# A change to a kernel

A Trainium2 kernel in Tile. Each change is traced through the code before it is run; then its result is given, and at the end why.

## The inputs

From the reference program:

~~~python
D_MODEL = 1024
BATCH = 1
SEQ = 1024
DEPTH = 2
GRID_W = 64
CTX_LEN = 256
D_MIX = D_MODEL
D_RET = D_MIX // 2
D_RWKV = D_MIX - D_RET
HEAD_DIM = 64
N_RET_HEADS = D_RET // HEAD_DIM
N_RWKV_HEADS = D_RWKV // HEAD_DIM
RET_CHUNK = 128
LORA_W = 64
LORA_A = 64
SHIFT_K = 3
D_SHIFT = 3 * D_RWKV + LORA_W + LORA_A
D_IN = 4 * D_RET + D_SHIFT + D_RWKV
ROPE_BASE = 10000.0
NORM_EPS = 1e-6
RWKV_GN_EPS = 64e-5
IN_SPLITS = [D_RET, 2 * D_RET, 3 * D_RET, 4 * D_RET, 4 * D_RET + D_SHIFT]
RWKV_SPLITS = [D_RWKV, 2 * D_RWKV, 3 * D_RWKV, 3 * D_RWKV + LORA_W]
kernel_name = 'hymba_retention_rwkv7_prefix_dit'
_drawn_inputs = setup_inputs
def setup_inputs(seed: int = 0) -> dict:
    key = jax.random.key(seed)
    ks = jax.random.split(key, 24)
    f32 = jnp.float32
    nrm = lambda k, shape, s: jax.random.normal(k, shape, f32) * s
    x = nrm(ks[0], (BATCH, SEQ, D_MODEL), 1.0)
    c = nrm(ks[1], (BATCH, D_MODEL), 1.0)
    ctx = nrm(ks[2], (BATCH, CTX_LEN, D_MODEL), 1.0)
    c_ctx = nrm(ks[3], (D_MODEL,), 1.0)
    norm_w = 1.0 + nrm(ks[4], (DEPTH, D_MODEL), 0.05)
    w_mod = nrm(ks[5], (DEPTH, D_MODEL, 3 * D_MODEL), 0.5 * D_MODEL ** -0.5)
    b_mod = nrm(ks[6], (DEPTH, 3 * D_MODEL), 0.02)
    w_in = nrm(ks[7], (DEPTH, D_MODEL, D_IN), D_MODEL ** -0.5)
    base_lg = jnp.asarray(np.log(1.0 - 2.0 ** (-5.0 - np.arange(N_RET_HEADS))).astype(np.float32))
    ret_log_gamma = base_lg * jnp.exp(nrm(ks[8], (DEPTH, 2, N_RET_HEADS), 0.1))
    ret_norm_w = 1.0 + nrm(ks[9], (DEPTH, D_RET), 0.05)
    base_shift = jnp.array([0.25, 0.5, 0.25], f32)[:, None]
    rwkv_shift_w = base_shift + nrm(ks[10], (DEPTH, SHIFT_K, D_SHIFT), 0.1)
    rwkv_w0 = jnp.linspace(-4.0, 1.0, D_RWKV, dtype=f32) + nrm(ks[11], (DEPTH, 2, D_RWKV), 0.2)
    rwkv_w2 = nrm(ks[12], (DEPTH, 2, LORA_W, D_RWKV), 0.5 * LORA_W ** -0.5)
    rwkv_a0 = nrm(ks[13], (DEPTH, 2, D_RWKV), 0.1)
    rwkv_a2 = nrm(ks[14], (DEPTH, 2, LORA_A, D_RWKV), 0.5 * LORA_A ** -0.5)
    rwkv_k_k = 0.85 + nrm(ks[15], (DEPTH, D_RWKV), 0.05)
    rwkv_k_a = 1.0 + nrm(ks[16], (DEPTH, D_RWKV), 0.05)
    rwkv_r_k = nrm(ks[17], (DEPTH, N_RWKV_HEADS, HEAD_DIM), 0.1)
    rwkv_ln_w = 1.0 + nrm(ks[18], (DEPTH, D_RWKV), 0.05)
    rwkv_ln_b = nrm(ks[19], (DEPTH, D_RWKV), 0.02)
    w_out = nrm(ks[20], (DEPTH, D_MIX, D_MODEL), D_MIX ** -0.5)
    final_norm_w = 1.0 + nrm(ks[21], (D_MODEL,), 0.05)
    return {'x': x, 'c': c, 'ctx': ctx, 'c_ctx': c_ctx, 'norm_w': norm_w, 'w_mod': w_mod,
            'b_mod': b_mod, 'w_in': w_in, 'ret_log_gamma': ret_log_gamma, 'ret_norm_w': ret_norm_w,
            'rwkv_shift_w': rwkv_shift_w, 'rwkv_w0': rwkv_w0, 'rwkv_w2': rwkv_w2, 'rwkv_a0': rwkv_a0,
            'rwkv_a2': rwkv_a2, 'rwkv_k_k': rwkv_k_k, 'rwkv_k_a': rwkv_k_a, 'rwkv_r_k': rwkv_r_k,
            'rwkv_ln_w': rwkv_ln_w, 'rwkv_ln_b': rwkv_ln_b, 'w_out': w_out, 'final_norm_w': final_norm_w}
def setup_inputs(seed=0):
    import zlib
    import numpy as np
    out = dict(_drawn_inputs(seed))
    spreads = {}
    factors = {'ret_norm_w': 5.714,
     'rwkv_w2': 3.35,
     'rwkv_a0': 6.0,
     'rwkv_k_k': 4.043,
     'rwkv_k_a': 2.911,
     'rwkv_ln_w': 5.803,
     'rwkv_ln_b': 8.0}
    for name, (base, spread) in spreads.items():
        noise = np.random.default_rng([zlib.crc32(name.encode()), seed]).standard_normal(out[name].shape)
        drawn = base * np.exp(spread * noise) if base else spread * noise
        out[name] = __import__('jax').numpy.asarray(drawn.astype(out[name].dtype))
    for name, factor in factors.items():
        out[name] = (out[name] * factor).astype(out[name].dtype)
    return out
~~~

## The kernel

This version passes the check below. Parts that the changes do not touch are left out, as marked.

~~~python
import itertools
import math
from contextlib import ExitStack
import numpy as np
import concourse.bass as bass
import concourse.tile as tile
from concourse import mybir
from concourse._compat import with_exitstack
F32 = mybir.dt.float32
F32R = mybir.dt.float32r
F16 = mybir.dt.float16
AF = mybir.ActivationFunctionType
ALU = mybir.AluOpType
AX = mybir.AxisListType
PSUM = bass.MemoryType.PSUM
DRAM = bass.MemoryType.DRAM
D = 1024
SEQ = 1024
CTX = 256
TOK = SEQ + CTX
NT = TOK // 128
DEPTH = 2
DH = 64
HALF = 512
NP = 4
GRID_W = 64
EPS = 1e-6
GN_EPS = 64e-5
C2 = 0.5 * math.exp(-0.5)
COL_Q, COL_K, COL_V, COL_G = 0, 512, 1024, 1536
COL_RW = 2048
COL_LORA = COL_RW + 1536
COL_GW = COL_RW + 1664
CHUNKS = [(0, 256), (256, 768), (768, 1280)]
CONV = [(0, 256, 0, 256), (256, 512, 256, 514), (512, 768, 511, 769), (768, 1024, 767, 1025), (1024, 1280, 1022, 1280)]
R_SHIFT, R_W0, R_A0, R_KA, R_KK, R_RK, R_LNW, R_LNB, R_RET = 0, 39, 47, 55, 59, 63, 67, 71, 75
N_ROWS = 79
LIVE = 3
LOOK = 2
def shape_constants():
# ... lines 41 to 43 left out
    m1 = np.zeros((128, 2, 128), np.float32)
# ... lines 45 to 52 left out
        same = (i[:, None] // (2 * b)) == (i[None] // (2 * b))
# ... lines 54 to 62 left out
    j = np.arange(128, dtype=np.float32)
    rel = j[None, :] - j[:, None]
    c["c_rel"] = np.stack([np.maximum(rel, 0), np.maximum(-rel, 0), 1.0 * (rel >= 0), 1.0 * (rel <= 0)], 1).astype(np.float32)
    c["c_qd"] = np.broadcast_to(np.stack([j + 1, 128 - j])[None], (128, 2, 128)).astype(np.float32).copy()
    c["c_kd"] = np.stack([127 - j, j], 1).astype(np.float32)
    nf = 16
    inv = (10000.0 ** (-np.arange(nf, dtype=np.float32) / nf)).astype(np.float32)
    t = np.arange(SEQ)
    cos = np.zeros((128, SEQ), np.float32)
    sin = np.zeros((128, SEQ), np.float32)
    for ch in range(128):
        e = ch % 64
        pos = (t // GRID_W if e < 32 else t % GRID_W).astype(np.float32)
        ang = (pos * inv[e % 16]).astype(np.float32)
        cos[ch] = np.cos(ang)
        sin[ch] = np.sin(ang) * (-1.0 if (e % 32) < 16 else 1.0)
# ... lines 79 to 81 left out
CONST_SHAPES = {k: v.shape for k, v in shape_constants().items()}
@with_exitstack
def hybrid_kernel(ctx: ExitStack, tc: tile.TileContext, a: dict, out: bass.AP, dbg: dict | None = None):
    nc = tc.nc
    dbg = dbg or {}
    ctx.enter_context(nc.allow_non_contiguous_dma(reason="strided slices"))
    const = ctx.enter_context(tc.tile_pool(name="const", bufs=1))
    lay = ctx.enter_context(tc.tile_pool(name="lay", bufs=1))
    hp = ctx.enter_context(tc.tile_pool(name="hp", bufs=1))
    wp = ctx.enter_context(tc.tile_pool(name="wp", bufs=1))
    pre = ctx.enter_context(tc.tile_pool(name="pre", bufs=1))
    psb = {}
    bufs_scan = dict(pj=2, m=2, inv=2, sq=2)
    bufs_dense = dict(pj=4, ch=2, sq=2)
    def banks(kind):
        if psb.get("kind") != kind:
            if psb:
                psb["cm"].__exit__(None, None, None)
            psb["cm"] = tc.tile_pool(name="ps", bufs=1, space=PSUM)
            psb["pool"] = psb["cm"].__enter__()
            psb["kind"] = kind
    def bank(tag, name):
        n = (bufs_scan if psb["kind"] == "scan" else bufs_dense)[tag]
        return psb["pool"].tile([128, 512], F32, tag=tag, name=name, bufs=n)
    banks("dense")
    ctx.callback(lambda: psb["cm"].__exit__(None, None, None))
    dram = ctx.enter_context(tc.tile_pool(name="dram", bufs=1, space=DRAM))
    def pj(name="pj"):
        return bank("pj", name)
    def pch(name="pch"):
        return bank("ch", name)
    def psq(name="psq"):
        return bank("sq", name)
    load = nc.sync.dma_start
    def behind(ins, first):
        tc.add_manual_dep(ins.ins, first.ins.name, mybir.DependencyInfo(mybir.DependencyClass.NoSync, mybir.DependencyReason.DATA),
                          reason="the first product of a bank clears its written bits")
    def cload(name, shape, dt=F32):
        t = const.tile(shape, F32, name=name)
        load(t, a[name])
        return t
    ident = cload("c_id", [128, 128])
    m1mask = cload("c_m1", [128, 2, 128])
    bones = cload("c_bo", [128, 128])
    kdix = cload("c_kd", [128, 2])
    id16 = const.tile([128, 64], F16, name="id16")
    lvm = const.tile([128, 2, 6, 64], F16, name="lvm")
    with tc.tile_pool(name="ctmp", bufs=1) as ctmp:
        lv32 = ctmp.tile([128, 768], F32, name="lv32")
        load(lv32, a["c_lv"])
        nc.vector.tensor_copy(lvm.rearrange("p d n t -> p (d n t)"), lv32)
        nc.vector.tensor_copy(id16[0:64], ident[0:64, 0:64])
        nc.vector.tensor_copy(id16[64:128], ident[64:128, 64:128])
    mhalf = const.tile([128, 1], F32, name="mhalf")
    nc.vector.memset(mhalf, -0.5)
    ones = const.tile([128, 64], F32, name="ones")
    nc.vector.memset(ones, 1.0)
    rowf = const.tile([128, 1], F32, name="rowf")
    nc.vector.memset(rowf, 1.0)
    nc.vector.memset(rowf[0:64], -0.5)
    bones2 = const.tile([128, 2], F32, name="bones2")
    nc.vector.tensor_copy(bones2, bones[:, 0:128:64])
    ring = {}
    at = {}
    def make_rings(sp):
        ring["cs"] = [sp.tile([128, 2, 2, 66], F32, name=f"cs{n}") for n in range(2)]
        ring["hi"] = [sp.tile([128, 2, 2, 128], F16, name=f"hib{n}") for n in range(2)]
        ring["wz"] = [sp.tile([128, 2, 2, 128], F32, name=f"wz{n}") for n in range(2)]
        for nm in ring:
            for t in ring[nm]:
                nc.gpsimd.memset(t, 0.0)
            at[nm] = 0
        at["lane"] = 0
    def turn(key):
        at[key] += 1
        return ring[key][(at[key] - 1) % len(ring[key])]
    def dscr(shape, name):
        return dram.tile(shape, F32, name=name)
# ... lines 160 to 166 left out
    def pow_mhalf(dst, src):
        n = 1
        for s in src.shape[1:]:
            n *= s
        m = mhalf
        if len(src.shape) == 2:
            b = m.to_broadcast([128, src.shape[1]])
        else:
            b = m.unsqueeze(2).to_broadcast([128, src.shape[1], src.shape[2]])
        nc.gpsimd.tensor_tensor(dst, src, b, ALU.pow)
    def adaln(pool):
        crow = pool.tile([16, 128], F32, name="crow")
        for k in range(8):
            load(crow[2 * k:2 * k + 1, :], a["c"][0:1, 128 * k:128 * k + 128])
            load(crow[2 * k + 1:2 * k + 2, :], a["c_ctx"][128 * k:128 * k + 128].unsqueeze(0))
        p = pj("pcT")
        nc.tensor.transpose(p[:, 0:16], crow, ident[0:16, 0:16])
        th = pool.tile([128, 16], F32, name="cth")
        nc.scalar.activation(th, p[:, 0:16], AF.Tanh, scale=0.5)
        sl = pool.tile([128, 16], F32, name="csl")
        nc.vector.scalar_tensor_tensor(sl, th, 1.0, p[:, 0:16], ALU.add, ALU.mult)
        nc.vector.tensor_scalar(sl, sl, 0.5, None, ALU.mult)
        for l in range(DEPTH):
            for half in range(2):
                c0 = half * 1536
                pt = [pj(f"pmod{n}") for n in range(3)]
                for k in range(8):
                    wm = pool.tile([128, 1536], F32, tag="wm", name="wm", bufs=3)
# ... lines 195 to 198 left out
                bm = pool.tile([2, 1536], F32, tag="bm", name="bm", bufs=2)
                load(bm, a["b_mod"][l:l + 1, c0:c0 + 1536].to_broadcast([2, 1536]))
                ms = pool.tile([2, 1536], F32, tag="ms", name="ms", bufs=2)
# ... lines 202 to 205 left out
    with tc.tile_pool(name="ada", bufs=1) as apool:
        adaln(apool)
    def w_block(src, c0, n=128):
        halves = []
        for hf in range(2):
            hi = wp.tile([128, 4, 128], F32R, tag="whi", name="whi", bufs=3)
            lo = wp.tile([128, 4, 128], F32R, tag="wlo", name="wlo", bufs=3)
            for qt in range(2):
                ks = slice(2 * qt, 2 * qt + 2)
                r0 = 512 * hf + 256 * qt
                raw = wp.tile([128, 2, 128], F32, tag="wraw", name="wraw", bufs=2)
                load(raw, src[r0:r0 + 256, c0:c0 + 128].rearrange("(k p) n -> p k n", p=128))
                nc.scalar.copy(hi[:, ks], raw)
                nc.gpsimd.tensor_tensor(lo[:, ks], raw, hi[:, ks].bitcast(F32), ALU.subtract)
            halves.append((hi, lo))
        return halves
    for l in range(DEPTH):
# ... lines 223 to 225 left out
        prow = lay.tile([N_ROWS, 128], F32, tag="prow", name="prow")
# ... lines 227 to 235 left out
        prm = lay.tile([128, N_ROWS], F32, tag="prm", name="prm")
        nc.vector.tensor_copy(prm, pp[:, 0:N_ROWS])
        hprm = lay.tile([128, 24], F32, tag="hprm", name="hprm")
        nc.vector.tensor_scalar(hprm[:, 0:20], prm[:, R_W0:R_W0 + 20], 0.5, None, ALU.mult)
        nc.vector.tensor_scalar(hprm[:, 20:24], prm[:, R_RET:R_RET + 4], 0.5, None, ALU.mult)
        ka2 = lay.tile([128, 4], F32, tag="ka2", name="ka2")
        nc.vector.tensor_scalar(ka2, prm[:, R_KA:R_KA + 4], -0.5, 1.0, ALU.mult, ALU.add)
        def shw(i, b):
            return prm[:, R_SHIFT + 13 * i + b:R_SHIFT + 13 * i + b + 1]
        def pcol(r, p):
            return prm[:, r + p:r + p + 1]
        def hw0(d, p):
            return hprm[:, 4 * d + p:4 * d + p + 1]
        def ha0(d, p):
            return hprm[:, 8 + 4 * d + p:8 + 4 * d + p + 1]
        def hka(p):
            return hprm[:, 16 + p:17 + p]
        def hret(p):
            return hprm[:, 20 + p:21 + p]
        h_hi = hp.tile([128, 8, TOK], F32R, tag="hhi", name="h_hi")
        h_lo = hp.tile([128, 8, TOK], F32R, tag="hlo", name="h_lo")
        with tc.tile_pool(name="ln", bufs=1) as ln:
            nwb = ln.tile([128, D], F32, name="nwb")
            load(nwb, a["norm_w"][l:l + 1, :].to_broadcast([128, D]))
            mods = {}
            for i, s in ((1, "c"), (0, "l")):
                shb = ln.tile([128, D], F32, name=f"shb{s}")
                scb = ln.tile([128, D], F32, name=f"scb{s}")
                load(shb, mod_d[l][i:i + 1, 0:D].to_broadcast([128, D]))
                load(scb, mod_d[l][i:i + 1, D:2 * D].to_broadcast([128, D]))
                nc.vector.scalar_tensor_tensor(scb, scb, 1.0, nwb, ALU.add, ALU.mult)
                mods[s] = (shb, scb)
            for tb in range(NT):
# ... lines 269 to 274 left out
                xt = ln.tile([128, D], F32, tag="xt", name="xt", bufs=2)
                load(xt, src)
                junk = ln.tile([128, D], F32, tag="junk", name="junk", bufs=2)
                ss = ln.tile([128, 1], F32, tag="ss", name="ss", bufs=3)
                nc.scalar.activation(junk, xt, AF.Square, accum_out=ss)
                rs = ln.tile([128, 1], F32, tag="rs", name="rs", bufs=3)
                nc.vector.tensor_scalar(ss, ss, 1.0 / D, EPS, ALU.mult, ALU.add)
                pow_mhalf(rs, ss)
                shb, scb = mods["c" if tb < 2 else "l"]
                hn = ln.tile([128, D], F32, tag="hn", name="hn", bufs=2)
                nc.vector.scalar_tensor_tensor(hn, xt, rs, scb, ALU.mult, ALU.mult)
                nc.vector.tensor_tensor(hn, hn, shb, ALU.add)
                for q in range(2):
                    p = pj("ptr")
                    for k in range(4):
                        kk = 4 * q + k
                        nc.tensor.transpose(p[:, 128 * k:128 * k + 128], hn[:, 128 * kk:128 * kk + 128], ident)
                    pv = p.rearrange("p (k t) -> p k t", k=4)
                    dh = h_hi[:, 4 * q:4 * q + 4, 128 * tb:128 * tb + 128]
                    nc.scalar.copy(dh, pv)
                    nc.vector.tensor_tensor(h_lo[:, 4 * q:4 * q + 4, 128 * tb:128 * tb + 128], pv,
                                            dh.bitcast(F32), ALU.subtract)
        def project(*args):
            for _ in project_steps(*args):
                pass
        def project_steps(c0, pieces, sink):
            halves = w_block(w_in, c0)
            for piece in pieces:
                t0, t1 = piece[0], piece[1]
                m0, m1 = piece[2:] if len(piece) == 4 else (t0, t1)
                p = pj("pproj")
                n = m1 - m0
                for hf in range(2):
                    hi, lo = halves[hf]
                    for k in range(4):
                        kk = 4 * hf + k
                        first, stop = kk == 0, kk == 7
                        nc.tensor.matmul(p[:, 0:n], hi[:, k, :], h_hi[:, kk, m0:m1], start=first, stop=False)
                        nc.tensor.matmul(p[:, 0:n], hi[:, k, :], h_lo[:, kk, m0:m1], start=False, stop=False)
                        nc.tensor.matmul(p[:, 0:n], lo[:, k, :], h_hi[:, kk, m0:m1], start=False, stop=stop)
                sink(p, m0, t0, t1)
                yield
        def conv(dst, p, m0, t0, t1, b):
            o, n = t0 - m0, t1 - t0
            a0 = 1 if t0 in (0, CTX) else 0
            a1 = 1 if t1 in (CTX, TOK) else 0
            nc.scalar.activation(dst, p[:, o:o + n], AF.Copy, scale=shw(1, b))
            nc.vector.scalar_tensor_tensor(dst[:, a0:n], p[:, o - 1 + a0:o + n - 1], shw(0, b), dst[:, a0:n], ALU.mult, ALU.add)
            nc.vector.scalar_tensor_tensor(dst[:, 0:n - a1], p[:, o + 1:o + n + 1 - a1], shw(2, b), dst[:, 0:n - a1],
                                           ALU.mult, ALU.add)
        def gate_sink(dst, pool):
            def sink(p, m0, t0, t1):
                n = t1 - t0
                th = pool.tile([128, 512], F32, tag="gth", name="gth", bufs=1)
                nc.scalar.activation(th[:, 0:n], p[:, 0:n], AF.Tanh, scale=0.5)
                nc.vector.scalar_tensor_tensor(dst[:, t0:t1], th[:, 0:n], 1.0, p[:, 0:n], ALU.add, ALU.mult)
            return sink
        out_tiles = list(range(2, NT)) if last else list(range(NT))
        def retention(rp, rpool, lgb, lgc, dmask, cs, sn, sbp):
            qt = rpool.tile([128, TOK], F32, tag="qt", name="qt")
            kt = pre.tile([128, TOK], F32, tag="pk", name="kt")
            vch = rpool.tile([128, TOK], F32, tag="vch", name="vch")
            vt = rpool.tile([128, NT, 128], F32, tag="vtk", name="vtk")
            gt = rpool.tile([128, TOK], F32, tag="gt", name="gt")
            def cp_sink(dst, scale):
                def sink(p, m0, t0, t1):
                    nc.scalar.activation(dst[:, t0:t1], p[:, 0:t1 - t0], AF.Copy, scale=scale)
                return sink
            def rope(x):
                for g in range(2):
                    sl = slice(CTX + 512 * g, CTX + 512 * g + 512)
                    tl = slice(512 * g, 512 * g + 512)
                    sw = rpool.tile([128, 512], F32, tag="rsw", name="rsw", bufs=1)
                    nc.vector.stream_shuffle(sw, x[:, sl], [(i + 16) % 32 for i in range(32)])
                    nc.gpsimd.tensor_tensor(sw, sw, sn[:, tl], ALU.mult)
                    nc.vector.tensor_tensor(x[:, sl], x[:, sl], cs[:, tl], ALU.mult)
                    nc.vector.tensor_tensor(x[:, sl], x[:, sl], sw, ALU.add)
# ... lines 352 to 363 left out
            qd = rpool.tile([128, 2, 128], F32, tag="qd", name="qd")
            kd = rpool.tile([128, 2, 2], F32, tag="kd", name="kd")
            cd = rpool.tile([128, 2], F32, tag="cd", name="cd")
# ... lines 367 to 372 left out
            for j in range(NT):
                pk = pch("pkt")
                nc.tensor.transpose(pk[:, 0:128], kt[:, 128 * j:128 * j + 128], ident)
                kk = rpool.tile([128, 2, 128], F32, tag="kkd", name="kkd", bufs=2)
# ... lines 377 to 385 left out
                incs = rpool.tile([128, 2, 64], F32, tag="incs", name="incs", bufs=NT)
# ... lines 387 to 403 left out
            for g in range(0, len(out_tiles), 2):
                js = out_tiles[g:g + 2]
                ob = rpool.tile([128, 2, 128], F32, tag="ob", name="ob", bufs=2)
                po = psq("po")
                for n, j in enumerate(js):
                    sl = slice(128 * j, 128 * j + 128)
                    qds = rpool.tile([128, 2, 128], F32, tag="qds", name="qds", bufs=2)
                    nc.gpsimd.tensor_tensor(qds, qt[:, sl].unsqueeze(1).to_broadcast([128, 2, 128]), qd, ALU.mult)
                    sm = rpool.tile([128, 256], F32, tag="smk", name="smk", bufs=2)
# ... lines 413 to 431 left out
                sq = rpool.tile([128, 4, 64], F32, tag="rsq", name="rsq", bufs=2)
                nc.scalar.activation(sq.rearrange("p g c -> p (g c)"), po[:, 0:256], AF.Square)
                st = rpool.tile([128, 4], F32, tag="rst", name="rst", bufs=2)
                nc.vector.tensor_reduce(st, sq, AX.X, ALU.add)
                nc.vector.tensor_scalar(st, st, 1.0 / DH, EPS, ALU.mult, ALU.add)
                rr = rpool.tile([128, 4], F32, tag="rrr", name="rrr", bufs=2)
# ... lines 438 to 443 left out
                mx = rpool.tile([128, 256], F32, tag="rmx", name="rmx", bufs=2)
# ... lines 445 to 447 left out
        with tc.tile_pool(name="ret", bufs=1) as rpool:
            inc_t = {}
            lgb = rpool.tile([128, 16], F32, name="lgb")
            load(lgb, a["ret_log_gamma"][l].rearrange("d h -> (d h)").unsqueeze(0).to_broadcast([128, 16]))
            lgc = rpool.tile([128, 8], F32, name="lgc")
            for h in range(2):
                nc.vector.tensor_copy(lgc[64 * h:64 * h + 64, :], lgb[64 * h:64 * h + 64, h:16:2])
            qdix = rpool.tile([128, 2, 128], F32, name="qdix")
            load(qdix, a["c_qd"])
            rel = rpool.tile([128, 4, 128], F32, name="rel")
            load(rel, a["c_rel"])
            dmask = rpool.tile([128, 1024], F32, name="dmask")
            for h in range(8):
                dm = dmask[:, 128 * h:128 * h + 128]
                t2 = rpool.tile([128, 2, 128], F32, tag="dmt", name="dmt", bufs=2)
# ... lines 463 to 466 left out
            cs = rpool.tile([128, SEQ], F32, name="cosb")
            sn = rpool.tile([128, SEQ], F32, name="sinb")
            load(cs, a["c_cos"])
            load(sn, a["c_sin"])
            sbp = [[rpool.tile([128, 128], F32, name=f"sbp{d}_{j}") for j in range(NT)] for d in range(2)]
# ... lines 472 to 476 left out
        la = pre.tile([128, TOK], F32, tag="la", name="la")
        def lsink(p, m0, t0, t1):
            conv(la[:, t0:t1], p, m0, t0, t1, 12)
            nc.scalar.activation(la[0:64, t0:t1], la[0:64, t0:t1], AF.Tanh)
        project(COL_LORA, CONV, lsink)
        def prestage(p):
            kt = pre.tile([128, TOK], F32, tag="pk", name="pk")
            rn = pre.tile([128, 20], F32, tag="rn", name="rn", bufs=2)
            def ksink(pp, m0, t0, t1):
                kc = kt[:, t0:t1]
                conv(kc, pp, m0, t0, t1, 4 + p)
                sq = pre.tile([128, 256], F32, tag="psq", name="psq", bufs=1)
                nc.scalar.activation(sq, kc, AF.Square, scale=pcol(R_KK, p))
                for j in range(2):
                    nc.tensor.matmul(pp[:, 264 + 2 * j:266 + 2 * j], sq[:, 128 * j:128 * j + 128], bones2, start=True, stop=True)
                i = t0 // 64
                nc.vector.tensor_scalar(rn[:, i:i + 4], pp[:, 264:268], 1e-24, None, ALU.max)
            def kappa():
                pow_mhalf(rn, rn)
                for t0 in range(0, TOK, 256):
# ... lines 497 to 503 left out
                    kp = pre.tile([128, 256], F32, tag="pkp", name="pkp", bufs=1)
# ... lines 505 to 507 left out
            def rsink(pp, m0, t0, t1):
                rc = pre.tile([128, 256], F32, tag="prc", name="prc", bufs=1)
                conv(rc, pp, m0, t0, t1, p)
                load(rkk_d[p][2][:, t0:t1], rc)
                nc.vector.scalar_tensor_tensor(kt[:, t0:t1], rc, pcol(R_RK, p), kt[:, t0:t1], ALU.mult, ALU.mult)
            def vsink(pp, m0, t0, t1):
                vc = pre.tile([128, 256], F32, tag="pvc", name="pvc", bufs=1)
# ... lines 515 to 517 left out
                vs = pre.tile([128, 256], F32, tag="pvs", name="vs", bufs=2)
# ... lines 519 to 530 left out
        def gates(p):
            def sink(pp, m0, t0, t1):
                gs = pre.tile([128, 256], F32, tag="gth", name="gs", bufs=2)
                th = pre.tile([128, 256], F32, tag="gth", name="gth", bufs=2)
                nc.scalar.activation(th, pp[:, 0:256], AF.Tanh, scale=0.5)
                nc.vector.scalar_tensor_tensor(gs, th, 1.0, pp[:, 0:256], ALU.add, ALU.mult)
                load(gat_d[p][:, t0:t1], gs)
            yield from project_steps(COL_GW + 128 * p, [(t, t + 256) for t in range(CTX if last else 0, TOK, 256)], sink)
        HR = [slice(0, 64), slice(64, 128)]
        orders = [list(range(NT)), [1, 0] + list(range(NT - 1, 1, -1))]
        def prep(sp, p, s, wz):
# ... lines 542 to 544 left out
            kkr = sp.tile([128, 3, 2, 2, 64], F32, tag="kkr", name="kkr", bufs=2)
            uv = sp.tile([128, 2, 2, 128], F32, tag="uv", name="uv", bufs=LIVE)
# ... lines 547 to 554 left out
            for w in range(2):
                for d in range(2):
                    lat = la[:, t0[d]:t0[d] + 128].rearrange("p (c t) -> p c t", c=2)
                    nc.tensor.matmul(pzv[:, w, :, d, :], wz[:, w, d, :], lat if d == 0 else lat[:, ::-1, :],
                                     start=True, stop=True)
            twt = sp.tile([128, 2, 2, 64], F32, tag="twt", name="twt", bufs=1)
            tat = sp.tile([128, 2, 2, 64], F32, tag="tat", name="tat", bufs=1)
# ... lines 562 to 566 left out
            for i in range(2):
                nc.vector.tensor_tensor_scan(cs[:, i, 0, 64:0:-1], ones[:, 0:64], twt[:, i, 0, ::-1], 0.0, ALU.add, ALU.add)
                nc.vector.tensor_tensor_scan(cs[:, i, 1, 1:65], ones[:, 0:64], twt[:, i, 1, :], 0.0, ALU.add, ALU.add)
            ep = sp.tile([128, 2, 2, 66], F32, tag="ep", name="ep", bufs=1)
            em = sp.tile([128, 2, 2, 66], F32, tag="em", name="em", bufs=1)
# ... lines 572 to 577 left out
            f = sp.tile([128, 2, 2], F32, tag="f", name="f", bufs=LIVE + 2)
            nc.gpsimd.tensor_copy(f, two(em)[:, :, 1:131:129])
            own = sp.tile([128, 2, 2, 128], F32, tag="own", name="own", bufs=LIVE)
            kx, kap, rx = kkr[:, 0], kkr[:, 1], kkr[:, 2]
            bk = sp.tile([128, 2, 2, 128], F32, tag="bk", name="bk", bufs=3)
            ke = sp.tile([128, 2, 128], F32, tag="ke", name="ke", bufs=1)
            km = sp.tile([128, 2, 128], F32, tag="km", name="km", bufs=1)
            nc.scalar.activation(km, two(tat), AF.Identity, bias=ka2[:, p:p + 1], scale=hka(p))
            nc.gpsimd.tensor_tensor(km, km, two(kx), ALU.mult)
            nc.vector.tensor_tensor(ke, two(kap), exc(em), ALU.mult)
            nc.vector.scalar_tensor_tensor(bk[:, :, :, 0:64], tat, 1.0, ke.rearrange("p i (d t) -> p i d t", d=2),
                                           ALU.add, ALU.mult)
            nc.vector.tensor_tensor(own[:, :, :, 64:128], kap, inc(ep), ALU.mult)
            if not skip_y:
                nc.gpsimd.tensor_tensor(own[:, :, :, 0:64], rx, exc(ep).rearrange("p i (d t) -> p i d t", d=2), ALU.mult)
            nc.vector.tensor_tensor(bk[:, :, :, 64:128], km.rearrange("p i (d t) -> p i d t", d=2),
                                    exc(em).rearrange("p i (d t) -> p i d t", d=2), ALU.mult)
            return dict(s=s, uv=uv, f=f, own=own, bk=bk, skip_y=skip_y)
        def prep2(sp, c):
            own, bk, skip_y = c["own"], c["bk"], c["skip_y"]
            q0 = 64 if skip_y else 0
            gq = sp.tile([128, 2, 2, 2, 128], F32, tag="gq", name="gq", bufs=LIVE)
            bt = sp.tile([128, 2, 2, 128], F32, tag="bt", name="bt", bufs=LIVE)
            quad = lambda t: t.rearrange("p (i d t) -> p i d t", i=2, d=2)
            for h in range(2):
                pm = quad(bank("m", "pm1"))
                for i in range(2):
                    for d in range(2):
                        nc.tensor.matmul(pm[:, i, d, q0:128], bk[HR[h], i, d, :], own[HR[h], i, d, q0:128],
                                         start=True, stop=True)
                for i in range(2):
                    nc.vector.tensor_tensor(gq[:, h, i, :, q0:128], pm[:, i, :, q0:128], m1mask[:, :, q0:128], ALU.mult)
            pt = quad(bank("m", "pbt"))
            for i in range(2):
                for d in range(2):
                    nc.tensor.transpose(pt[:, i, d, :], bk[:, i, d, :], ident)
            nc.scalar.activation(bt, pt, AF.Copy, scale=rowf)
            hi = turn("hi")
            idb = ident[0:64, 0:64].unsqueeze(1).unsqueeze(1).to_broadcast([64, 2, 2, 64])
            for h in range(2):
                nc.vector.tensor_tensor(hi[HR[h], :, :, 64 * h:64 * h + 64], gq[0:64, h, :, :, 64:128], idb, ALU.add)
            lane = at["lane"] = 1 - at["lane"]
            pc = bank("inv", "pinv")
            q = pc[:, 0:256].rearrange("p (i d t) -> p i d t", i=2, d=2)
            tzp = pc.rearrange("p (i d s t) -> p i d s t", i=2, d=2, s=2)
            ID = [(i, d) for i in range(2) for d in range(2)]
            idr = lambda t: t.rearrange("p i d t -> p (i d) t")
            tz = None
            for n in range(6):
                tzn = sp.tile([128, 2, 2, 2, 64], F16, tag=f"tz{lane}", name="tz", bufs=2)
                for i, d in ID:
                    nc.tensor.matmul(q[:, i, d, :], hi[:, i, d, :], id16 if n == 0 else tz[:, i, d, 0, :],
                                     start=True, stop=True)
                mk = lvm[:, :, n, :]
                if n == 0:
                    xx = tzn[:, :, :, 0, :]
                else:
                    xx = sp.tile([128, 2, 2, 64], F16, tag=f"xx{lane}", name="xx", bufs=1)
                nc.vector.tensor_tensor(xx, q, mk.unsqueeze(1).to_broadcast([128, 2, 2, 64]), ALU.mult)
                for i, d in ID:
                    for r in HR:
                        if n == 0:
                            nc.tensor.matmul(tzp[r, i, d, 1, :], xx[r, i, d, :], id16[r, :], start=True, stop=True)
                        else:
                            nc.tensor.matmul(tzp[r, i, d, 0, :], tz[r, i, d, 1, :], xx[r, i, d, :], start=True, stop=True)
                            nc.tensor.matmul(tzp[r, i, d, 1, :], xx[r, i, d, :], tz[r, i, d, 1, :], start=True, stop=True)
                if n == 0:
                    nc.scalar.copy(tzn[:, :, :, 1, :], tzp[:, :, :, 1, :])
                else:
                    nc.scalar.copy(tzn.rearrange("p i d s t -> p (i d s t)"), pc)
                tz = tzn
            it = sp.tile([128, 2, 2, 64], F16, tag="it", name="it", bufs=1)
            nc.gpsimd.tensor_tensor(idr(it), id16.unsqueeze(1).to_broadcast([128, 4, 64]),
                                    tz[:, :, :, 0, :].rearrange("p i d t -> p (i d) t"), ALU.subtract)
            t32 = sp.tile([64, 2, 2, 2, 64], F32, tag="t32", name="t32", bufs=1)
            for h in range(2):
                nc.gpsimd.tensor_copy(t32[:, h], tz[HR[h], :, :, 0, :])
            for i, d in ID:
                for h in range(2):
                    nc.tensor.matmul(q[HR[h], i, d, :], gq[0:64, h, i, d, 64:128], t32[:, h, i, d, :], start=True, stop=True)
            e = sp.tile([128, 2, 2, 64], F16, tag="e", name="e", bufs=1)
            nc.vector.scalar_tensor_tensor(e, q, -1.0, it, ALU.mult, ALU.add)
            for i, d in ID:
                for r in HR:
                    nc.tensor.matmul(q[r, i, d, :], e[r, i, d, :], tz[r, i, d, 1, :], start=True, stop=True)
            z1 = sp.tile([128, 2, 2, 64], F16, tag="z1", name="z1", bufs=1)
            nc.vector.tensor_tensor(z1, q, tz[:, :, :, 1, :], ALU.add)
            for i, d in ID:
                for r in HR:
                    nc.tensor.matmul(q[r, i, d, :], e[r, i, d, :], z1[r, i, d, :], start=True, stop=True)
            z2 = sp.tile([128, 2, 2, 64], F32, tag="z2", name="z2", bufs=LIVE)
            nc.vector.tensor_tensor(z2, q, tz[:, :, :, 1, :], ALU.add)
            c.update(gq=gq, bt=bt, z2=z2)
        def seq(sp, cur, nxt, st, ys):
            s, uv, gq, bt, z2, own = cur["s"], cur["uv"], cur["gq"], cur["bt"], cur["z2"], cur["own"]
            if s == 0:
                st = sp.tile([128, 2, 64], F32, tag="st", name="st", bufs=3)
                nc.gpsimd.memset(st, 0.0)
            for i in range(2):
                pq = bank("sq", "pseq").rearrange("p (k d t) -> p k d t", k=4, d=2)
                first = []
                for h in range(2):
                    for d in range(2):
                        wm = nc.tensor.matmul(pq[HR[h], 0, d, :], gq[:, h, i, d, 64:128], uv[:, i, d, 64 * h:64 * h + 64],
                                              start=(d == 0), stop=False, skip_group_check=True)
                        if d == 0:
                            first.append(wm)
                        else:
                            behind(wm, first[h])
                def more(k, h, d, lhs, rhs, stop=False):
                    rm = nc.tensor.matmul(pq[HR[h], k, d, :], lhs, rhs, start=False, stop=stop, skip_group_check=True)
                    behind(rm, first[h])
                for d in range(2):
                    for h in range(2):
                        more(0, h, d, own[HR[h], i, d, 64:128], st[HR[h], d, :], True)
                w = sp.tile([128, 2, 64], F32, tag="w", name="w", bufs=2)
                nc.scalar.copy(w, pq[:, 0])
                for d in range(2):
                    for h in range(2):
                        more(1, h, d, z2[HR[h], i, d, :], w[HR[h], d, :], True)
                nf = cur["f"][:, 1, :] if i == 0 else (nxt["f"][:, 0, :] if nxt is not None else None)
                for d in range(2):
                    for h in range(2):
                        if nf is not None:
                            more(2, h, d, ident[HR[h], HR[h]], st[HR[h], d, :])
                        if not cur["skip_y"]:
                            more(3, h, d, own[HR[h], i, d, 0:64], st[HR[h], d, :])
                nc.scalar.copy(uv[0:64, i, :, 0:64], pq[0:64, 1])
                nc.vector.tensor_copy(uv[0:64, i, :, 64:128], pq[64:128, 1])
                for d in range(2):
                    for h in range(2):
                        if nf is not None:
                            more(2, h, d, bt[:, i, d, 64 * h:64 * h + 64], uv[:, i, d, 64 * h:64 * h + 64], True)
                for d in range(2):
                    for h in range(2):
                        if not cur["skip_y"]:
                            more(3, h, d, gq[:, h, i, d, 0:64], uv[:, i, d, 64 * h:64 * h + 64], True)
                if nf is not None:
                    st = sp.tile([128, 2, 64], F32, tag="st", name="st", bufs=3)
                    nc.vector.tensor_tensor(st, pq[:, 2], nf.unsqueeze(2).to_broadcast([128, 2, 64]), ALU.mult)
                if not cur["skip_y"]:
                    for d in range(2):
                        m, c = orders[d][s], (i if d == 0 else 1 - i)
                        if (m, c) in ys:
                            nc.vector.tensor_tensor(ys[m][:, c, :], pq[:, 3, d, :], ys[m][:, c, :], ALU.add)
                        else:
                            if m not in ys:
                                ys[m] = sp.tile([128, 2, 64], F32, tag="ym", name="ym", bufs=12)
                            nc.scalar.copy(ys[m][:, c, :], pq[:, 3, d, :])
                        ys[(m, c)] = True
            return st
        def readout(sp, p, j0, j1, ys):
            yc = sp.tile([128, 2, 2, 64], F32, tag="yc", name="yc", bufs=1)
            sm = sp.tile([128, 2, 2], F32, tag="gsm", name="gsm", bufs=2)
            for n, j in enumerate((j0, j1)):
                nc.vector.tensor_reduce(sm[:, n, :], ys[j], AX.X, ALU.add)
            nc.vector.tensor_scalar(sm, sm, -1.0 / DH, None, ALU.mult)
            for n, j in enumerate((j0, j1)):
                nc.vector.tensor_tensor(yc[:, n], ys[j], sm[:, n, :].unsqueeze(2).to_broadcast([128, 2, 64]), ALU.add)
            sq = sp.tile([128, 4, 64], F32, tag="gsq", name="gsq", bufs=1)
            ycf = yc.rearrange("p n c v -> p (n c) v")
            nc.scalar.activation(sq, ycf, AF.Square)
            st = sp.tile([128, 4], F32, tag="gst", name="gst", bufs=2)
            nc.vector.tensor_reduce(st, sq, AX.X, ALU.add)
            nc.vector.tensor_scalar(st, st, 1.0 / DH, GN_EPS, ALU.mult, ALU.add)
            rr = sp.tile([128, 4], F32, tag="grr", name="grr", bufs=2)
            pow_mhalf(rr, st)
            nc.vector.tensor_tensor(ycf, ycf, rr.unsqueeze(2).to_broadcast([128, 4, 64]), ALU.mult)
            pt = pj("pyt")
            for n in range(2):
                for c in range(2):
                    for r in HR:
                        nc.tensor.matmul(pt[r, 128 * n + 64 * c:128 * n + 64 * c + 64], yc[r, n, c, :], ident[r, r],
                                         start=True, stop=True)
            bo = sp.tile([128, 2, 128], F32, tag="bo", name="bo", bufs=1)
            gt = sp.tile([128, 2, 128], F32, tag="gt", name="gt", bufs=1)
            js = slice(j0, j1 + 1, j1 - j0)
            tv = lambda t: t.rearrange("p (j t) -> p j t", t=128)[:, js, :]
            load(bo, tv(bon_d[p]))
            load(gt, tv(gat_d[p]))
            yb = sp.tile([128, 2, 128], F32, tag="yb", name="yb", bufs=1)
            nc.scalar.activation(yb.rearrange("p n t -> p (n t)"), pt[:, 0:256], AF.Identity,
                                 bias=pcol(R_LNB, p), scale=pcol(R_LNW, p))
            nc.vector.tensor_tensor(yb, yb, bo, ALU.add)
            nc.vector.scalar_tensor_tensor(yb, yb, 0.5, gt, ALU.mult, ALU.mult)
            load(tv(mix_d[4 + p]), yb)
        def features(p):
            yield from prestage(p)
        for _ in features(0):
            pass
        banks("scan")
        with tc.tile_pool(name="scan", bufs=1) as sp:
            make_rings(sp)
            stages = {}
            wzs = {}
            def ahead(g):
                p, s = divmod(g, NT)
                if p < NP:
                    if s == 0:
                        wzs[p] = turn("wz")
                        for i in range(2):
                            load(wzs[p][HR[i], i, :, :],
                                 a["rwkv_a2" if i else "rwkv_w2"][l][:, :, 128 * p:128 * p + 128].rearrange("d k n -> k d n"))
                    stages[g] = prep(sp, p, s, wzs[p])
                if 0 <= g - 1 < NP * NT:
                    prep2(sp, stages[g - 1])
            for g in range(LOOK + 1):
                ahead(g)
            for p in range(NP):
                fill = features(p + 1) if p + 1 < NP else iter(())
                n_fill, left = 20, 20
                st, ys = None, {}
                for s in range(NT):
                    g = p * NT + s
                    if s == NT - LOOK - 1:
                        for _ in fill:
                            pass
                    st = seq(sp, stages.pop(g), stages.get(g + 1) if s + 1 < NT else None, st, ys)
                    ahead(g + LOOK + 1)
                    want = n_fill * (NT - LOOK - 1 - 1 - s) // (NT - LOOK - 1)
                    while left > want:
                        next(fill, None)
                        left -= 1
                    if s == 1 and not last:
                        readout(sp, p, 0, 1, ys)
                    if s >= 6:
                        readout(sp, p, 11 - s, s, ys)
        if f"mix{l}" in dbg:
            for b in range(8):
                load(dbg[f"mix{l}"][128 * b:128 * b + 128, :] if not last else dbg[f"mix{l}"][128 * b:128 * b + 128, CTX:],
                     mix_d[b] if not last else mix_d[b][:, CTX:])
        banks("dense")
        with tc.tile_pool(name="op", bufs=1) as op:
            who = hp.tile([128, 8, D], F32R, tag="hhi", name="who")
            wlo = hp.tile([128, 8, D], F32R, tag="hlo", name="wlo")
            for k in range(8):
                raw = op.tile([128, D], F32, tag="mt", name="oraw", bufs=2)
                load(raw, a["w_out"][l, 128 * k:128 * k + 128, :])
                nc.scalar.copy(who[:, k, :], raw)
                nc.vector.tensor_tensor(wlo[:, k, :], raw, who[:, k, :].bitcast(F32), ALU.subtract)
            gates = {}
            for i, s in ((1, "c"), (0, "l")):
                if i == 1 and last:
                    continue
                g = op.tile([128, D], F32, tag=f"gate{s}", name=f"gate{s}")
                load(g, mod_d[l][i:i + 1, 2 * D:3 * D].to_broadcast([128, D]))
                gates[s] = g
            if last:
                fw = op.tile([128, D], F32, tag="gatec", name="fw")
                load(fw, a["final_norm_w"].unsqueeze(0).to_broadcast([128, D]))
            for tb in out_tiles:
                mt = op.tile([128, 8, 128], F32, tag="mt", name="mt", bufs=2)
                for b in range(8):
                    load(mt[:, b, :], mix_d[b][:, 128 * tb:128 * tb + 128])
                mh = op.tile([128, 8, 128], F32R, tag="mh", name="mh", bufs=2)
                ml = op.tile([128, 8, 128], F32R, tag="ml", name="ml", bufs=2)
                nc.scalar.copy(mh, mt)
                nc.vector.tensor_tensor(ml, mt, mh.bitcast(F32), ALU.subtract)
                if l > 0:
# ... lines 837 to 841 left out
                xt = op.tile([128, D], F32, tag="oxt", name="oxt", bufs=2)
                load(xt, src)
                g = gates["c" if tb < 2 else "l"]
                xo = op.tile([128, D], F32, tag="oxo", name="oxo", bufs=2)
# ... lines 846 to 856 left out
                else:
                    ss = op.tile([128, 1], F32, tag="oss", name="oss", bufs=2)
                    rs = op.tile([128, 1], F32, tag="ors", name="ors", bufs=2)
# ... lines 860 to 864 left out
_INS = ['x', 'c', 'ctx', 'c_ctx', 'norm_w', 'w_mod', 'b_mod', 'w_in', 'ret_log_gamma', 'ret_norm_w',
        'rwkv_shift_w', 'rwkv_w0', 'rwkv_w2', 'rwkv_a0', 'rwkv_a2', 'rwkv_k_k', 'rwkv_k_a', 'rwkv_r_k',
        'rwkv_ln_w', 'rwkv_ln_b', 'w_out', 'final_norm_w']
_OUTS = [((1, SEQ, D), 'float32')]
def kernel(**inputs):
# ... lines 870 to 880 left out
    for key, arr in arrays.items():
        args[key[3:-5]] = nc.dram_tensor(key, arr.shape, _mybir.dt.from_np(arr.dtype), kind="ExternalInput").ap()
    outs = []
    for i, (shape, dtype) in enumerate(_OUTS):
        dt = _mybir.dt.from_np(_np.dtype(dtype))
        outs.append(nc.dram_tensor(f"out_{i}_dram", shape, dt, kind="ExternalOutput").ap())
# ... lines 887 to 892 left out
~~~

## The check

Each version is built for the chip and then run in the instruction-level simulator with its race detector on. The run must end, and the outputs must be finite and agree with the reference within bounds. A version can fail by a data race, a semaphore race, a deadlock, NaN or inf, wrong values, a read of memory that it has not written, or a refusal by the build. The simulator fills memory that was never written with NaN and refuses most reads of bytes that still belong to an earlier tile. Tile gives a tile its slot at its first write; tiles of one tag take their slots in the order in which the code first writes them, while other ready work may be reordered; a deadlock over slots is found when the kernel is built.

## Change 1, to the kernel above

~~~diff
--- before.py
+++ after.py
@@ -91,7 +91,7 @@
     wp = ctx.enter_context(tc.tile_pool(name="wp", bufs=1))
     pre = ctx.enter_context(tc.tile_pool(name="pre", bufs=1))
     psb = {}
-    bufs_scan = dict(pj=2, m=2, inv=2, sq=2)
+    bufs_scan = dict(pj=1, m=2, inv=3, sq=2)
     bufs_dense = dict(pj=4, ch=2, sq=2)
     def banks(kind):
         if psb.get("kind") != kind:
@@ -116,6 +116,9 @@
     def behind(ins, first):
         tc.add_manual_dep(ins.ins, first.ins.name, mybir.DependencyInfo(mybir.DependencyClass.NoSync, mybir.DependencyReason.DATA),
                           reason="the first product of a bank clears its written bits")
+    def after(ins, other):
+        tc.add_manual_dep(ins.ins, other.ins.name, mybir.DependencyInfo(mybir.DependencyClass.NoSync, mybir.DependencyReason.DATA),
+                          reason="spreads dense products over the scan's steps")
     def cload(name, shape, dt=F32):
         t = const.tile(shape, F32, name=name)
         load(t, a[name])
@@ -125,6 +128,8 @@
     bones = cload("c_bo", [128, 128])
     kdix = cload("c_kd", [128, 2])
     id16 = const.tile([128, 64], F16, name="id16")
+    eye16 = const.tile([128, 128], F16, name="eye16")
+    nc.vector.tensor_copy(eye16, ident)
     lvm = const.tile([128, 2, 6, 64], F16, name="lvm")
     with tc.tile_pool(name="ctmp", bufs=1) as ctmp:
         lv32 = ctmp.tile([128, 768], F32, name="lv32")
@@ -145,7 +150,7 @@
     at = {}
     def make_rings(sp):
         ring["cs"] = [sp.tile([128, 2, 2, 66], F32, name=f"cs{n}") for n in range(2)]
-        ring["hi"] = [sp.tile([128, 2, 2, 128], F16, name=f"hib{n}") for n in range(2)]
+        ring["hi"] = [sp.tile([128, 2, 2, 128], F16, name=f"hib{n}") for n in range(3)]
         ring["wz"] = [sp.tile([128, 2, 2, 128], F32, name=f"wz{n}") for n in range(2)]
         for nm in ring:
             for t in ring[nm]:
@@ -297,6 +302,7 @@
         def project(*args):
             for _ in project_steps(*args):
                 pass
+        anchor = []
         def project_steps(c0, pieces, sink):
             halves = w_block(w_in, c0)
             for piece in pieces:
@@ -309,7 +315,9 @@
                     for k in range(4):
                         kk = 4 * hf + k
                         first, stop = kk == 0, kk == 7
-                        nc.tensor.matmul(p[:, 0:n], hi[:, k, :], h_hi[:, kk, m0:m1], start=first, stop=False)
+                        ins = nc.tensor.matmul(p[:, 0:n], hi[:, k, :], h_hi[:, kk, m0:m1], start=first, stop=False)
+                        if first and anchor:
+                            after(ins, anchor[-1])
                         nc.tensor.matmul(p[:, 0:n], hi[:, k, :], h_lo[:, kk, m0:m1], start=False, stop=False)
                         nc.tensor.matmul(p[:, 0:n], lo[:, k, :], h_hi[:, kk, m0:m1], start=False, stop=stop)
                 sink(p, m0, t0, t1)
@@ -579,7 +587,7 @@
             nc.gpsimd.tensor_copy(f, two(em)[:, :, 1:131:129])
             own = sp.tile([128, 2, 2, 128], F32, tag="own", name="own", bufs=LIVE)
             kx, kap, rx = kkr[:, 0], kkr[:, 1], kkr[:, 2]
-            bk = sp.tile([128, 2, 2, 128], F32, tag="bk", name="bk", bufs=3)
+            bk = sp.tile([128, 2, 2, 128], F32, tag="bk", name="bk", bufs=2)
             ke = sp.tile([128, 2, 128], F32, tag="ke", name="ke", bufs=1)
             km = sp.tile([128, 2, 128], F32, tag="km", name="km", bufs=1)
             nc.scalar.activation(km, two(tat), AF.Identity, bias=ka2[:, p:p + 1], scale=hka(p))
@@ -616,7 +624,7 @@
             idb = ident[0:64, 0:64].unsqueeze(1).unsqueeze(1).to_broadcast([64, 2, 2, 64])
             for h in range(2):
                 nc.vector.tensor_tensor(hi[HR[h], :, :, 64 * h:64 * h + 64], gq[0:64, h, :, :, 64:128], idb, ALU.add)
-            lane = at["lane"] = 1 - at["lane"]
+            lane = at["lane"] = (at["lane"] + 1) % 3
             pc = bank("inv", "pinv")
             q = pc[:, 0:256].rearrange("p (i d t) -> p i d t", i=2, d=2)
             tzp = pc.rearrange("p (i d s t) -> p i d s t", i=2, d=2, s=2)
@@ -646,17 +654,24 @@
                 else:
                     nc.scalar.copy(tzn.rearrange("p i d s t -> p (i d s t)"), pc)
                 tz = tzn
-            it = sp.tile([128, 2, 2, 64], F16, tag="it", name="it", bufs=1)
-            nc.gpsimd.tensor_tensor(idr(it), id16.unsqueeze(1).to_broadcast([128, 4, 64]),
-                                    tz[:, :, :, 0, :].rearrange("p i d t -> p (i d) t"), ALU.subtract)
             t32 = sp.tile([64, 2, 2, 2, 64], F32, tag="t32", name="t32", bufs=1)
-            for h in range(2):
-                nc.gpsimd.tensor_copy(t32[:, h], tz[HR[h], :, :, 0, :])
+            nc.scalar.copy(t32[:, 0], tz[HR[0], :, :, 0, :])
+            nc.vector.tensor_copy(t32[:, 1], tz[HR[1], :, :, 0, :])
+            first = None
+            for i, d in ID:
+                tm = nc.tensor.matmul(q[:, i, d, :], eye16, tz[:, i, d, 0, :], start=first is None, stop=False,
+                                      skip_group_check=True)
+                if first is not None:
+                    behind(tm, first)
+                first = first or tm
             for i, d in ID:
                 for h in range(2):
-                    nc.tensor.matmul(q[HR[h], i, d, :], gq[0:64, h, i, d, 64:128], t32[:, h, i, d, :], start=True, stop=True)
+                    tm = nc.tensor.matmul(q[HR[h], i, d, :], gq[0:64, h, i, d, 64:128], t32[:, h, i, d, :], start=False,
+                                          stop=True, skip_group_check=True)
+                    behind(tm, first)
             e = sp.tile([128, 2, 2, 64], F16, tag="e", name="e", bufs=1)
-            nc.vector.scalar_tensor_tensor(e, q, -1.0, it, ALU.mult, ALU.add)
+            nc.vector.scalar_tensor_tensor(idr(e), idr(q), -1.0, id16.unsqueeze(1).to_broadcast([128, 4, 64]),
+                                           ALU.mult, ALU.add)
             for i, d in ID:
                 for r in HR:
                     nc.tensor.matmul(q[r, i, d, :], e[r, i, d, :], tz[r, i, d, 1, :], start=True, stop=True)
@@ -668,7 +683,7 @@
             z2 = sp.tile([128, 2, 2, 64], F32, tag="z2", name="z2", bufs=LIVE)
             nc.vector.tensor_tensor(z2, q, tz[:, :, :, 1, :], ALU.add)
             c.update(gq=gq, bt=bt, z2=z2)
-        def seq(sp, cur, nxt, st, ys):
+        def seq(sp, cur, nxt, st, ys, marks):
             s, uv, gq, bt, z2, own = cur["s"], cur["uv"], cur["gq"], cur["bt"], cur["z2"], cur["own"]
             if s == 0:
                 st = sp.tile([128, 2, 64], F32, tag="st", name="st", bufs=3)
@@ -684,6 +699,7 @@
                             first.append(wm)
                         else:
                             behind(wm, first[h])
+                marks.append(first[0])
                 def more(k, h, d, lhs, rhs, stop=False):
                     rm = nc.tensor.matmul(pq[HR[h], k, d, :], lhs, rhs, start=False, stop=stop, skip_group_check=True)
                     behind(rm, first[h])
@@ -792,12 +808,16 @@
                     if s == NT - LOOK - 1:
                         for _ in fill:
                             pass
-                    st = seq(sp, stages.pop(g), stages.get(g + 1) if s + 1 < NT else None, st, ys)
+                    marks = []
+                    st = seq(sp, stages.pop(g), stages.get(g + 1) if s + 1 < NT else None, st, ys, marks)
                     ahead(g + LOOK + 1)
-                    want = n_fill * (NT - LOOK - 1 - 1 - s) // (NT - LOOK - 1)
-                    while left > want:
+                    want = n_fill * (NT - LOOK - 2 - s) // (NT - LOOK - 1)
+                    n_now = max(left - want, 0)
+                    for j in range(n_now):
+                        anchor[:] = [marks[2 * j // n_now]]
                         next(fill, None)
                         left -= 1
+                    anchor.clear()
                     if s == 1 and not last:
                         readout(sp, p, 0, 1, ys)
                     if s >= 6:
~~~

### Trace

1. Inventory, in diff order.
 - `bufs_scan`: tag pj goes 2→1 and inv 2→3, while m and sq stay at 2.
 - `after`: a new NoSync edge helper.
 - `eye16`: an F16 [128,128] constant, 256 B per partition.
 - `hib{n}`: 2→3 tiles.
 - `project_steps`: the first product of each piece may get an edge to `anchor[-1]`.
 - `bk`: bufs 3→2.
 - `lane`: modulo 3, so tags tz0..tz2 and xx0..xx2.
 - Tail of `prep2`: `it` is removed, `t32` is filled by Scalar and Vector, four `eye16` products are accumulated in `q`, and `e` is formed from `id16`.
 - `seq`: gets `marks` and appends `first[0]`.
 - Fill loop: `n_now` with anchors.

2. PSUM space. Scan tags take 1+2+3+2 = 8 banks, and [128,512] F32 is 2 KiB, one bank each. The physical count is 8. Dense is unchanged at 4+2+2.

3. Does one pj slot deadlock? The printed users in scan are `pproj` and `pyt`. In `project_steps`, `p` is written by 24 products, read by `sink`, and never read after `yield`, so no pj tile spans two `next` calls. `ksink` uses `pp[:, 264:268]` of its own tile. `rsink` and the gates sink open no second bank. `readout` writes `pt` and reads it once for `yb`. Each tile therefore releases after work that precedes the next tile in code. `vsink`, `kappa` and the opening of `prep` are partly left out; a second pj tile opened there while `pp` is still read later cannot be judged.

4. Does the anchor edge form a cycle? In `seq`, i=0 appends `first[0]` and i=1 appends another, so `marks` has length 2 per step. NT=10, LOOK=2.
 - s=0: `want` = 20*6//7 = 17, `n_now` = 3, indices 2*j//3 = 0, 0, 1.
 - s=3: before it `left` = 20*4//7 = 11 and `want` = 20*3//7 = 8, again 3.
 - s=6: `want` = 0 and `left` = 2, indices 0, 1.
 - s=7: `fill` is already drained, `want` = -20//7 = -3, three empty `next` calls, indices 0, 0, 1.
 No index reaches 2. `NT - LOOK - 2 - s` equals the old expression. Every edge points from a later product to an already emitted TensorE product of `seq`, so it agrees with code order. With the single pj slot, the previous pj tile also comes earlier in code and `seq` needs no later pj tile. No cycle closes. `anchor.clear()` precedes `readout` and the drain at s=7, and `if first and anchor` reads a boolean `first`, so an empty list is never indexed.

5. Is `bk` with two slots enough? `ahead(g)` emits `prep(g)`, which writes bk g, then `prep2(g-1)`, the last reader of bk g-1. At g=0 slot A is filled. At g=1 slot B is filled and `prep2(0)` reads A. At g=2 slot A is needed, and its readers, the `pm1` products and `pbt` transposes of `prep2(0)`, are already emitted. At g=40, `p < NP` fails and only `prep2(39)` runs. `seq` takes uv, gq, bt, z2, own and f but no bk. The slots suffice, with less lookahead.

6. Third `hi` tile and third lane. `make_rings` memsets every tile in `ring[nm]`, the third included, before `turn` hands it out; `prep2` writes only the diagonal blocks, so the off-diagonal zeros persist. `turn` uses `len(ring[key])` = 3. Lanes run 1, 2, 0, 1. Within a lane, tz n-1 and tz n occupy two slots; tz n is first written by the copy after products that read tz n-1, and tz n-2 has no reader left. With n=5 last, `tz` has both s halves from `nc.scalar.copy(... pc)`. Pool `sp` has these tags at equal shapes.

7. Removed block. `it` was id16 − tz0 on GpSimd, and `t32` used two GpSimd copies. No hand-written wait goes with them. `t32[:, 0]` now comes from partitions 0:64 through Scalar, `t32[:, 1]` from 64:128 through Vector, one SBUF input each, shape [64,2,2,64]. Both halves are written before the `gq` products read them. Tile orders these through the tile accesses.

8. Do the written bits in `q` survive? `pc` is one bank. The first product, (i,d)=(0,0), has start=True and M=128, so it clears the bank on all four quadrants and writes columns 0:64. The products for (0,1), (1,0), (1,1) have start=False onto columns 64:256, whose bits are now clear: each overwrites and sets. `behind(tm, first)` keeps them after the clear. The eight `gq` products are start=False onto HR[h] rows of the same columns; each overlaps an `eye16` product emitted earlier, so it lands second and adds. The Trainium skill's PSUM page gives exactly this: `first_mm` clears the whole bank over written quadrants, and a later product overwrites where the bit is clear and adds where it is set. It also says a second `first_mm` in the bank would break the group, so the neighbours matter.

9. Neighbours of that group. Before it come the n=5 `tzp` products with start=True. The scalar copy reads all of `pc`, hence waits for them all, and the new first product overwrites columns the copy read, so it follows the copy. After it, `q[r, i, d, :]` with start=True reads `e`, and `e` reads all 256 columns of `q`. No clear falls inside the group. The other banks belong to other tiles.

10. Could TensorE row tiles collide here? `eye16` spans K=128; the `gq` products use rows 0:64 only, all from one row tile. The full-array product and a rows 0:64 product write the same bank, and the TensorE page states that products complete in program order. The named collision concerns different row tiles of one tiling mode; these eight share one row tile.

11. Algebra. Before: e = −(GᵀT) + (I − T). Now q = T + GᵀT and e = −q + id16, the same value. `eye16` is exact in F16 and times F16 `tz` gives T unrounded in fp32; the old `it` rounded to F16 first. Shapes: `idr(e)`, `idr(q)` and the broadcast are all [128,4,64]. The Vector op has one PSUM tensor input and one SBUF input. F16 with F16 and F32 with F32 operands are paired.

12. `first = first or tm`: the object carries `.ins`; if it tested false, `first` would still end as an object, but start would stay tied to `first is None`, false after the first trip. The edge would then name a later product of the same run, still behind the clear through the chain. Harmless.

13. `eye16` is written from the loaded `ident` in `const`, and its first reader comes much later. Space in scan: tz +2048, xx +512, hi +1024, eye16 +256, bk −2048, `it` −512, net +1280 B per partition. The full total cannot be formed, as parts of `pre` are unseen; the printed scan-time tiles come to roughly 200 KiB against about 208 usable.

14. Weighing. No printed line gives a fault. The riskiest new access is the accumulation in `q`, closed by `start=first is None` with `behind(tm, first)` and by `e` reading the whole of `q`. What remains is the unseen sinks under `pj=1` and the space margin. The forecast is a pass.

Verdict before the run: it passes the check (chance of passing: 83 in 100).

### Result

The version passed the check.

## Why change 1 passed

A near version failed with a data race:

~~~text
PsumBankConflict: PSUM bank conflict (core 0): PE WRITE(pinv_5097) and the earlier PE WRITE(pinv_5097) both use PSUM bank 2, partitions 64-95, and nothing orders them: the earlier instruction is PE instruction #2908 and engine PE is only synchronized with PE instructions through #2867. PSUM collision: two Tensor Engine matmuls from different row tiles (stationary operands at SBUF partitions 64 and 0, tiling mode 64x64) write the same PSUM bank quadrant (partitions 64-127 and 64-127) without ordering. The PE array runs different row tiles of one tiling mode concurrently; on trn2 this is NRT error 1004 (PSUM_COLLISION) at 4 or more fp32 columns per matmul and silently wrong sums at 1-2 columns [cut]
~~~

From that version to this one:

~~~diff
--- before.py
+++ after.py
@@ -129,4 +129,6 @@
     kdix = cload("c_kd", [128, 2])
     id16 = const.tile([128, 64], F16, name="id16")
+    eye16 = const.tile([128, 128], F16, name="eye16")
+    nc.vector.tensor_copy(eye16, ident)
     lvm = const.tile([128, 2, 6, 64], F16, name="lvm")
     with tc.tile_pool(name="ctmp", bufs=1) as ctmp:
@@ -656,17 +658,16 @@
             nc.scalar.copy(t32[:, 0], tz[HR[0], :, :, 0, :])
             nc.vector.tensor_copy(t32[:, 1], tz[HR[1], :, :, 0, :])
-            first = {}
+            first = None
             for i, d in ID:
-                for h in range(2):
-                    tm = nc.tensor.matmul(q[HR[h], i, d, :], id16[HR[h]], tz[HR[h], i, d, 0, :], start=h not in first,
-                                          stop=False, skip_group_check=True)
-                    if h in first:
-                        behind(tm, first[h])
-                    first.setdefault(h, tm)
+                tm = nc.tensor.matmul(q[:, i, d, :], eye16, tz[:, i, d, 0, :], start=first is None, stop=False,
+                                      skip_group_check=True)
+                if first is not None:
+                    behind(tm, first)
+                first = first or tm
             for i, d in ID:
                 for h in range(2):
                     tm = nc.tensor.matmul(q[HR[h], i, d, :], gq[0:64, h, i, d, 64:128], t32[:, h, i, d, :], start=False,
                                           stop=True, skip_group_check=True)
-                    behind(tm, first[h])
+                    behind(tm, first)
             e = sp.tile([128, 2, 2, 64], F16, tag="e", name="e", bufs=1)
             nc.vector.scalar_tensor_tensor(idr(e), idr(q), -1.0, id16.unsqueeze(1).to_broadcast([128, 4, 64]),
~~~

The place most open to failure is the sum now built in `q`. The products with `gq[0:64, h, i, d, 64:128]` have their stationary operand at partition 0, yet for h=1 they write `q[HR[1], ...]`, partitions 64-127.

The near version put T there with `id16[HR[h]]`, whose h=1 operand starts at partition 64. Both kinds run in 64x64 mode on the same bank quadrants, and nothing but `behind`, a NoSync edge, stood between them. The message reports stationary partitions 64 and 0, both writing 64-127; in the tile `pinv` only the h=1 `gq` products write 64-127 from partition 0, and the other row-64 products are kept from them by the copy into `tz` and by `e`, so these two kinds are the pair. The message gives the rule: different row tiles of one tiling mode run concurrently. The Trainium skill's PSUM page agrees.

Here `eye16` spans all 128 rows, so T comes from one full-array product per (i, d). The eight `gq` products share row tile 0, so no pair of row tiles is left inside the group.

The `gq` products also stand in the kernel before the change. There the preceding row-64 writes to `tzp` were drained by `nc.scalar.copy(tzn..., pc)`, which feeds `t32`. That copy still stands between them and `eye16`, and `e`, reading all of `q`, separates the group from the later `e[r, ...]` products.

The single start on `eye16` clears the bits of all four quadrants, and each `eye16` product then sets the bits of its own columns, so the `gq` products add.

The trace in hindsight. Step 10 decided the race question: it asked about row tiles, noted that `eye16` takes K=128 and that the eight `gq` products use one row tile. Its appeal to completion in program order would not be enough alone, since the near version's products were also in program order and the message still reports a collision.

Step 14 names the right access, but its closing lines guard the written bits; against the collision the guard is the full-height `eye16`.

Step 3 left unseen `pj` users in `vsink`, `kappa` and `prep` open, and step 13 rested on a rough space total; the pass settles both for the build and the simulator. A chip run is not run.

To carry over. When an accumulation in one PSUM bank gains a product, compare the start partitions of the stationary operands of all products that write the same quadrants: different row tiles of one tiling mode need a real wait or an explicit drain between them, and a NoSync edge is neither.
